# A change to a kernel

A Trainium2 kernel in raw Bass. Each change is traced through the code before it is run; then its result is given, and at the end why.

## The inputs

From the reference program:

~~~python
D_MODEL = 1024
BATCH = 1
SEQ = 512
DEPTH = 1
EPS = 1e-6
HG_HEADS = 8
HG_DK = 128
HG_DV = D_MODEL // HG_HEADS
HG_KW = HG_HEADS * HG_DK
HG_VW = HG_HEADS * HG_DV
HG_CHUNK = 32
CONV_WIDTH = D_MODEL
CONV_K = 31
IN_SIZES = (HG_KW, HG_KW, HG_VW, HG_VW, CONV_WIDTH, CONV_WIDTH, D_MODEL, D_MODEL)
IN_SPLITS = tuple(int(s) for s in np.cumsum(IN_SIZES)[:-1])
N_IN = sum(IN_SIZES)
PEER_HEADS = 8
PEER_NKEYS = 128
PEER_EXPERTS = PEER_NKEYS * PEER_NKEYS
PEER_DQ = 256
PEER_TOPK = 16
PEER_BLOCK = 128
DEPTH_2 = 2
N_MIXERS = 3
HEAD_DIM = 64
BLOCK = 128
D_FF = 4 * D_MODEL
A_HEADS = D_MODEL // HEAD_DIM
A_GROUPS = ((128, 1, 6), (512, 4, 5), (2048, 16, 5))
B_HEADS = D_MODEL // (2 * HEAD_DIM)
C_HEADS = D_MODEL // HEAD_DIM
C_KV_HEADS = 4
C_GROUP = C_HEADS // C_KV_HEADS
GRID_W = 64
ROPE_THETA = 10000.0
AXIS_ROPE_DIM = HEAD_DIM // 2
NUM_BUCKETS = 32
REL_MAX_DISTANCE = 1024
REL_BIAS_HEADS = A_HEADS
_drawn_inputs = setup_inputs
def setup_inputs(seed=0):
    out = dict(first_inputs(seed))
    for name, value in second_inputs(seed + 1).items():
        if name != "x":
            out[name + "_2"] = value
    return out
def setup_inputs(seed=0):
    import zlib
    import numpy as np
    out = dict(_drawn_inputs(seed))
    spreads = {}
    factors = {'ada_b': 2.876,
     'norm1_g': 6.731,
     'hg_norm_g': 8.0,
     'conv_b': 7.927,
     'conv_ln_g': 8.0,
     'conv_ln_b': 8.0,
     'norm2_g': 6.133,
     'norm_mix_g_2': 4.848,
     'norm_final_g_2': 8.237,
     'b_lambda_2': 4.903,
     'b_subln_g_2': 46.441,
     'norm_mlp_g_2': 3.424}
    for name, (base, spread) in spreads.items():
        noise = np.random.default_rng([zlib.crc32(name.encode()), seed]).standard_normal(out[name].shape)
        drawn = base * np.exp(spread * noise) if base else spread * noise
        out[name] = jnp.asarray(drawn.astype(out[name].dtype))
    for name, factor in factors.items():
        out[name] = (out[name] * factor).astype(out[name].dtype)
    return out
~~~

## The kernel

This version passes the check below. Parts that the changes do not touch are left out, as marked.

~~~python
import itertools
from contextlib import ExitStack, contextmanager
import numpy as np
import concourse.bass as bass
from concourse import mybir
from concourse.alu_op_type import AluOpType as ALU
P = 128
T = 512
D = 1024
KT = D // P
TT = T // P
EPS = 1e-6
HEADS = 8
CONV_K = 31
LEVELS = (64, 32, 16, 8, 4, 2, 1)
PEER_HEADS, NKEYS, TOPK = 8, 128, 16
SLOTS = PEER_HEADS * TOPK
# ... lines 18 to 23 stand in the diff
ORDER = (3, 0, 1, 2)
FIRST, HOT, BETWEEN = 24, 24, 12
U_BUFS, V_BUFS = 5, 4
LAMBDA_INIT = 0.8 - 0.6 * float(np.exp(-0.3))
NEG = -1.0e30
LOWEST = -3.0e38
STRIP = T + (TT - 1) * P
RING = 4
BANKS = 4
Q_ADA1, Q_HEADS, Q_GATES, Q_WA, Q_WB, Q_WOUT, Q_WQ, Q_PEER = 0, 2, 6, 10, 11, 12, 13, 15
Q_QKV_A, Q_WO_A, Q_MLP_A = 47, 50, 51
Q_QKV_B, Q_WO_B, Q_MLP_B, Q_END = 59, 62, 63, 71
# ... lines 36 to 45 left out
RS_HEAD, RS_LN, RS_B = 1, 9, 15
SPLIT_NORM = {0: 0, 1: 1, 3: 2, 4: 3, 5: 4, 6: 5}
# ... lines 48 to 53 stand in the diff
    def value(self):
        v = self.count
# ... lines 56 to 58 left out
    def mark(self, ins):
        ins.then_inc(self.sem, 1)
        self.count += 1
    def wait(self):
        self.eng.wait_ge(self.sem, self.value())
    def done(self, ins):
        self.mark(ins)
        self.wait()
# ... lines 67 to 72 left out
    def loop(self, n, per):
        at = self.count
        with self.eng.Fori(0, n) as i:
            self.regs.append((i, per))
            yield i
            self.regs.pop()
        assert self.count - at == per, (self.count - at, per)
        self.count = at + n * per
def build(nc, panels, xT, cols, consts, lmask, keysT, oh, rel, blam, ada_rest, u_rows, v_rows, outT, gdram, adram, btab, strips_dram):
# ... lines 82 to 84 left out
    AX = mybir.AxisListType
    v_, s_, g_, t_ = nc.vector, nc.scalar, nc.gpsimd, nc.tensor
    ctx = ExitStack()
    with ctx:
        def sb(name, shape, dt=F32):
# ... lines 90 to 95 left out
        def sem(name):
            return ctx.enter_context(nc.semaphore(name))
        ps = ctx.enter_context(nc.psum_tensor("ps", [P, 8, 512], F32))
# ... lines 99 to 103 left out
        uT, uT_r = both("uT", [P, KT, T])
        ring, ring_r = both("ring", [P, RING, KT, P])
        high_w = sb("high_w", [P, RING, KT, P], F32R)
        sq, sq_r = both("sq", [P, KT, T])
        st = sb("st", [P, 4, T])
        ms, sr, rt, rstd = (st[:, n, :] for n in range(4))
# ... lines 110 to 112 left out
        between_r = sb("between", [P, 19968 - 4 * KT * T], F32R)
        part_x = sb("part_x", [P, KT, T], F32R)
        sb("rest", [P, 27520 - 19968 - KT * T])
# ... lines 116 to 120 left out
        ident, iota = cst[:, 0:P], cst[:, P:2 * P]
        def view(at, *shape):
            n = int(np.prod(shape))
            a = arena[:, at:at + n]
            if len(shape) == 1:
                return a
            names = "abcd"[:len(shape)]
            return a.rearrange("p (" + " ".join(names) + ") -> p " + " ".join(names),
                               **{names[k]: shape[k] for k in range(1, len(shape))})
        og, cv, sga, sgb = (view(4096 * n, KT, T) for n in range(4))
        og_r, cv_r, sga_r = parts[:3]
        at = 4096
# ... lines 133 to 196 left out
        qT, kT = (view(4096 * n, KT, T) for n in range(2))
        qT_r, kT_r = parts[:2]
        vtok = view(8192, TT, D)
        pb = view(12288, 2, 2, TT, T)
# ... lines 201 to 210 stand in the diff
        nm = sb("nm", [P, 4, TT])
        rz = sb("rz", [P, 2, TT])
        zt = sb("zt", [P, 4, TT])
# ... lines 214 to 219 left out
        w_slot = [sem(f"w_slot{i}") for i in range(RING)]
        hi_ready, lo_ready = sem("hi_ready"), sem("lo_ready")
        gemm_done = sem("gemm_done")
        bank_free = [sem(f"bank_free{i}") for i in range(BANKS)]
# ... lines 224 to 227 left out
        dve_step, ones_set = sem("dve_step"), sem("ones_set")
# ... lines 229 to 233 left out
        strips_out = sem("strips_out")
# ... lines 235 to 239 left out
        lvl_done, lvl_evac, v_free = sem("lvl_done"), sem("lvl_evac"), sem("v_free")
        o_copied, osq_ready, og_ready = sem("o_copied"), sem("osq_ready"), sem("og_ready")
# ... lines 242 to 248 left out
        hot_ready, gmm_done, g_evac = (sem(n) for n in ("hot_ready", "gmm_done", "g_evac"))
# ... lines 250 to 257 left out
        vt_done, vt_sb = sem("vt_done"), sem("vt_sb")
# ... lines 259 to 271 stand in the diff
        out_done, carried = sem("out_done"), sem("carried")
# ... lines 273 to 316 left out
        def _(pe):
# ... lines 318 to 594 left out
            def attention(s, r, q_qkv, q_wo):
# ... lines 596 to 600 left out
                def token_major(j):
                    pe.wait_ge(bank_free[j % BANKS], 2 * (q_qkv + 2) + j // BANKS + 1)
                    if 8 * s + j >= 2:
                        pe.wait_ge(vt_sb, 8 * s + j - 1)
                    for tt in range(TT):
                        last = t_.transpose(ps[:, 4 + j % 2, tt * P:(tt + 1) * P], vf[:, j % 2, tt * P:(tt + 1) * P], ident)
                    last.then_inc(vt_done, 1)
                for j in range(8):
                    panel(q_qkv + 2, j, (uT_r, sq_r))
                    if j:
                        token_major(j - 1)
                token_major(7)
# ... lines 613 to 627 stand in the diff
                    for hh in range(2):
                        own = slice(64 * hh, 64 * hh + 64)
                        t_.matmul(ps[:, (2 * qt + hh) % BANKS, :], qT[own, n, qt * P:(qt + 1) * P], kT[own, n, :],
                                  start=True, stop=True).then_inc(a["lg_done"], 1)
                def turn(par, src, u, qt):
                    pe.wait_ge(a["pn_ready"], u * 4 + (qt + 1))
                    pe.wait_ge(a["pt_ready"], u * 4 + (qt + 1))
                    for kt in range(TT):
                        last = t_.transpose(ps[:, 4 + qt % 2, kt * P:(kt + 1) * P],
                                            pb[:, par, src, qt, kt * P:(kt + 1) * P], ident)
                    last.then_inc(a["tr_done"], 1)
                def weighted(n, par, hh, u, kt):
# ... lines 640 to 659 stand in the diff
                    if u:
                        pe.wait_ge(b_out, u)
                    for qt in range(TT):
                        last = t_.matmul(ps[:, 7, qt:qt + 1], sq[:, 0, qt * P:(qt + 1) * P], ones[:, 0:1], start=True, stop=True)
                    last.then_inc(stat_done, 1)
                def spread_b(u):
                    pe.wait_ge(rs_sqrt, u + RS_B + 1)
                    for qt in range(TT):
                        last = t_.matmul(ps[:, 7, qt * P:(qt + 1) * P], norm_b[:, 2, qt:qt + 1].to_broadcast([P, P]), ident,
                                         start=True, stop=True)
                    last.then_inc(b_spread, 1)
                def round_b(n):
                    for p in range(TT):
# ... lines 673 to 679 left out
                        for qt in ((), (0,), (1, 2), (3,))[p]:
                            turn(n % 2, 0, n, qt)
                        if p == 2 and n >= 2:
                            spread_b(n - 2)
                    if n == B_HEADS - 1:
# ... lines 685 to 702 stand in the diff
                                             start=True, stop=True)
                    last.then_inc(alb_done, 1)
# ... lines 705 to 727 left out
        def _(act):
# ... lines 729 to 835 left out
            def head(h, hh, q8, ahead, before=True, last=False):
# ... lines 837 to 862 left out
                for n in range(7):
# ... lines 864 to 873 left out
                    s_.activation(db[:, n % 2, :], db[:, n % 2, :], ACT.Exp).then_inc(e_ready, 1)
# ... lines 875 to 880 left out
                if not (isinstance(h, int) and h == HEADS - 1):
# ... lines 882 to 890 stand in the diff
            value_copy(Q_HEADS, 2)
            head(0, 0, Q_HEADS, 2, before=False)
            make_strips(0)
            with act.Fori(0, HEADS // 2 - 2) as i:
# ... lines 895 to 1094 left out
                down(e + 1)
                last_before(5 if s == 1 else 7, e + 2)
# ... lines 1097 to 1104 stand in the diff
                    s_.activation(vtok[:, :, j * P:(j + 1) * P], ps[:, 4 + j % 2, :].rearrange("p (a b) -> p a b", a=TT),
                                  ACT.Copy).then_inc(vt_sb, 1)
                for j in range(24):
# ... lines 1108 to 1110 left out
                        root(RS_NORM[2 if s == 0 else 5], 3 if s == 0 else 6)
                    if j == 1 and s == 0:
# ... lines 1113 to 1119 stand in the diff
                        token_major(j - 17)
                token_major(7)
                def exp(n, par, hh, qt, e=None):
                    act.wait_ge(a["nm_ready"], n * 8 + ((4 * hh + qt if e is None else e) + 1))
                    s_.activation(pb[:, par, hh, qt, :], pb[:, par, hh, qt, :], ACT.Exp, bias=nm[:, 2 * par + hh, qt:qt + 1], scale=-1.0,
                                  accum_out=zt[:, 2 * par + hh, qt:qt + 1]).then_inc(a["p_ready"], 1)
                def turned(to, u, qt):
# ... lines 1127 to 1142 stand in the diff
                    act.wait_ge(a["o_ready"], u + 2)
                    act.wait_ge(stat_done, u + RS_B)
                    s_.activation(sq[:, 0, :], sq[:, 1 + u % 2, :], ACT.Square).then_inc(bsq_ready, 1)
                def high_b(u):
                    act.wait_ge(b_out, u + 1)
                    s_.activation(kT_r[:, u, :], act_out[:, 0, :], ACT.Copy).then_inc(b_high, 1)
                def round_b(n):
                    more = n + 1 < B_HEADS
                    for e in range(2 * TT):
                        if more:
                            exp(n + 1, (n + 1) % 2, e % 2, e // 2, e)
                            if e >= 6 and n + 3 < B_HEADS:
                                strips(2 * n + 6 + e % 2, e % 2)
                        if e == TT - 1 and n:
                            copied_b(n - 1)
                        if e >= TT - 1 and e < 2 * TT - 1:
# ... lines 1159 to 1194 stand in the diff
                else:
                    strips(2, 0)
                    strips(3, 1)
# ... lines 1198 to 1216 left out
        def _(ve):
# ... lines 1218 to 1222 left out
            def carry_waits():
                ve.sem_inc(carried, 1)
# ... lines 1225 to 1672 left out
            S.wait()
            down(0, q + GROUPS - 1, 3)
            norms_2_3()
            def attention(s, q_qkv):
                a = att[s]
                if s:
                    rsqrt(RS_NORM[5], D)
# ... lines 1680 to 1693 stand in the diff
                            S.mark(v_.scalar_tensor_tensor(out=hT[:, k, :], in0=hT[:, k, :], scalar=col("final", k), in1=sr[:],
# ... lines 1695 to 1728 stand in the diff
                    S.done(v_.reciprocal(rz[:, 1, :], z[1]))
                    S.mark(v_.scalar_tensor_tensor(out=zeps[:, n, :], in0=z[0], scalar=EPS, in1=z[0], op0=ALU.mult, op1=ALU.mult))
                    S.done(v_.scalar_tensor_tensor(out=rz[:, 0, :], in0=z[0], scalar=lamc[:, 3:4], in1=rz[:, 1, :],
                                                   op0=ALU.mult, op1=ALU.mult))
                def combine_b(n, qt):
                    v_.scalar_tensor_tensor(out=pb[:, n % 2, 0, qt, :], in0=pb[:, n % 2, 1, qt, :], scalar=rz[:, 0, qt:qt + 1],
                                            in1=pb[:, n % 2, 0, qt, :], op0=ALU.mult, op1=ALU.add).then_inc(a["pn_ready"], 1)
# ... lines 1736 to 1758 left out
                def round_b(n):
                    for e in range(2 * TT):
                        if n + 1 < B_HEADS:
                            if e < 2:
                                strip_wait(n + 1, e)
# ... lines 1764 to 1770 left out
                            root_b(n - 2)
# ... lines 1772 to 1790 stand in the diff
                    S.done(v_.tensor_tensor(gm[:, 1, :], wg[:, 0, :], wg[:, 1, :], ALU.add))
                    S.done(v_.tensor_tensor(gm[:, 1, :], gm[:, 1, :], wg[:, 2, :], ALU.add))
                    S.done(v_.reciprocal(gm[:, 2, :], gm[:, 1, :]))
# ... lines 1794 to 1808 stand in the diff
                    ve.wait_ge(o_high, KT)
                    v_.tensor_tensor(qT_r[:, 7, :], qT[:, 7, :], kT_r[:, 7, :], ALU.subtract).then_inc(a["oT_ready"], 1)
                else:
                    for e in range(2 * TT):
                        if e < 2:
                            strip_wait(0, e)
# ... lines 1815 to 1831 left out
            norm(7, lambda k: col("final2", k))
# ... lines 1833 to 1839 stand in the diff
            for s in (f_ready, lvl_evac, o_copied, att[1]["o_ready"]):
                po.sem_inc(s, 1)
            def low(i, j):
                po.wait_ge(hi_ready, i * RING + (j + 1))
                g_.tensor_tensor(ring_r[:, j], ring[:, j], high_w[:, j], ALU.subtract).then_inc(lo_ready, 1)
            def second_attention():
# ... lines 1846 to 1892 stand in the diff
            at_b = 8 * (Q_WO_B - Q_HEADS) // RING
            at_gates = 8 * (Q_GATES - Q_HEADS) // RING
            with po.Fori(0, at_gates) as i:
# ... lines 1896 to 1899 left out
            for k in range(KT):
                for j in range(RING):
                    if j == 2:
                        po.wait_ge(og_high, k + 1)
                        g_.tensor_tensor(og_r[:, k, :], og[:, k, :], sq_r[:, k, :], ALU.subtract).then_inc(og_low, 1)
# ... lines 1905 to 1929 left out
            for n in range(16 * GROUPS):
                low(at_peer + n // RING, n % RING)
                if n == 14:
                    po.wait_ge(expert_ready, 1)
# ... lines 1934 to 1938 left out
                        gather_v(k)
# ... lines 1940 to 1956 stand in the diff
            low(at_b, RING - 1)
            with po.Fori(0, N_SPLIT // RING - at_b - 1) as i:
                for j in range(RING):
# ... lines 1960 to 1997 left out
    s_, t_ = np.arange(P)[:, None], np.arange(P)[None, :]
# ... lines 1999 to 2009 left out
    h0 = 0
    for g, (win, dil, nh) in enumerate(A_GROUPS):
# ... lines 2012 to 2028 left out
        args.append(nc.dram_tensor(name, a.shape, mybir.dt.from_np(a.dtype), kind="ExternalInput").ap())
# ... lines 2030 to 2032 left out
    btab = nc.dram_tensor("btab", [2, A_HEADS, 1024], F32, kind="Internal").ap()
    strips_dram = nc.dram_tensor("strips_dram", [2 * A_HEADS, P, STRIP], F32, kind="Internal").ap()
# ... lines 2035 to 2039 left out
~~~

## The check

Each version is built for the chip and then run in the instruction-level simulator with its race detector on. The run must end, and the outputs must be finite and agree with the reference within bounds. A version can fail by a data race, a semaphore race, a deadlock, NaN or inf, wrong values, a read of memory that it has not written, or a refusal by the build. The simulator fills memory that was never written with NaN and refuses most reads of bytes that still belong to an earlier tile. The race detector takes semaphore waits and drains, with what follows from them, as order. Queue order serves between TensorE's matmuls and transposes, except in the row-tile case below; on another engine it does not order a compute instruction's write after an earlier compute instruction's read, whatever the distance. It also counts as data races, when nothing orders them, two engines on one PSUM bank and 32-partition quadrant, reads included; two matmuls from different row tiles of one tiling mode into one bank and quadrant; and two Pool instructions in which different Q7 cores both read or both write the same 16 partitions, the cores being counted from each operand's start partition. A wait on an engine's compute instruction covers its earlier compute instructions. Most reads of SBUF or PSUM bytes last written under another tensor's name are refused, padding included.

## Change 1, to the kernel above

~~~diff
--- before.py
+++ after.py
@@ -18,6 +18,9 @@
 A_HEADS = 16
 A_GROUPS = ((128, 1, 6), (512, 4, 5), (2048, 16, 5))
 B_HEADS = 8
+CLASSES = 4
+NEAR = A_GROUPS[0][2] // 2
+PAIRS_A = A_HEADS // 2
 GROUPS = 16
 DENSE = T - P
 DENSE_TILES = DENSE // P
@@ -48,6 +51,14 @@
 FOLDED = (3, 4, 5, 6)
 SUMMED = {1: 0, 2: 6, 4: 20, 5: 27, 6: 34, 7: 41}
 SQUARED = {0: 0, 1: 8, 2: 16, 4: 32, 5: 40, 6: 48, 7: 56}
+def keys_of(n, qt):
+    return range(max(0, qt - 1), min(TT, qt + 2)) if n < NEAR else range(qt, qt + 1)
+def by_class(x):
+    return x.rearrange("p (i r) -> p r i", r=CLASSES)
+def classes(x):
+    return x.rearrange("p (r i) -> p r i", r=CLASSES)
+def copies_a(n, e):
+    return 8 * n + e + 1 if n < NEAR else 8 * NEAR + 2 * (n - NEAR) + e % 2 + 1
 class Steps:
     def __init__(self, eng, sem):
         self.eng, self.sem, self.count, self.regs = eng, sem, 0, []
@@ -201,10 +212,8 @@
         strip = view(20480, 2, STRIP)
         strip_b = [strip, sq[:].rearrange("p a b -> p (a b)")[:, 3 * T:3 * T + 2 * STRIP].rearrange("p (a b) -> p a b", a=2)]
         pt = view(22272, 2, TT, T)
-        staged_0 = [between_r[:, T * n:T * n + T] for n in range(6)]
-        staged_in = [[uT_r[:, n, :] for n in range(6)], [uT_r[:, 6, :], uT_r[:, 7, :]] + [sq_r[:, n, :] for n in range(3, 7)]]
         vf = view(22272, 2, T)
-        vs = view(26368, 2, TT, P)
+        near_spare = view(26368, T)
         zs = slot[:, :, 0:A_HEADS * TT].rearrange("p a (b c) -> p a b c", c=TT)
         wg = sb("wg", [P, 3, TT])
         gm = sb("gm", [P, 4, TT])
@@ -259,13 +268,14 @@
         v_copied, v_turned = sem("v_copied"), sem("v_turned")
         g_in = [sem(f"g_in{i}") for i in range(2)]
         hid_ready = [sem(f"hid_ready{i}") for i in range(3)]
-        strip_in = [[sem(f"strip_in{s}{i}") for i in range(2 + 2 * s)] for s in range(2)]
+        strip_in = [[sem(f"strip_in{s}{i}") for i in range(4)] for s in range(2)]
         att = []
         for s in range(2):
             att.append({n: sem(f"{n}_{s}") for n in (
-                "staged", "lg_done", "nm_ready", "p_ready", "pn_ready", "tr_done", "pt_ready", "av_done",
-                "o_ready", "oT_ready", "lse", "v_staged", "zeroed")})
+                "lg_done", "nm_ready", "p_ready", "pn_ready", "tr_done", "pt_ready", "av_done",
+                "o_ready", "oT_ready", "lse")})
         al_ready, alb_done, weighed = sem("al_ready"), sem("alb_done"), sem("weighed")
+        near_lse, near_rows = sem("near_lse"), sem("near_rows")
         o_high, b_spread = sem("o_high"), sem("b_spread")
         b_high, b_out = sem("b_high"), sem("b_out")
         bsq_ready = sem("bsq_ready")
@@ -613,15 +623,68 @@
                 pe.wait_ge(vt_sb, 8 * s + 8)
                 for b in range(BANKS):
                     pe.wait_ge(bank_free[b], 2 * (q_qkv + 3))
-                def logit(n, par, hh, qt):
-                    if qt == 0:
-                        pe.wait_ge(a["staged"], n * 10 + (5 * hh + 5))
-                    if not (isinstance(n, int) and n * 8 + 4 * hh + qt < 4):
-                        pe.wait_ge(a["nm_ready"], n * 8 + (4 * hh + qt - 3))
-                    to = staged_0 if isinstance(n, int) and n == 0 else staged_in[par]
-                    q2, k2, kl = to[hh], to[2 + hh], to[4 + hh]
-                    t_.matmul(ps[:, qt, :], q2[:, qt * P:(qt + 1) * P], k2, start=True, stop=False)
-                    t_.matmul(ps[:, qt, :], q2[:, qt * P:(qt + 1) * P], kl, start=False, stop=True).then_inc(a["lg_done"], 1)
+                def logit_out(n, qt, hh):
+                    if n < NEAR:
+                        return ps[:, (2 * qt + hh) % BANKS, 0:P * len(keys_of(n, qt))]
+                    return ps[:, 2 * ((n + 1) % 2) + hh, qt * P:(qt + 1) * P]
+                def logits_a(n, qt):
+                    free = 8 * n + 2 * qt - 2 if n < NEAR else 8 * NEAR - 2 if n == NEAR else 8 * (n - 1)
+                    if free > 0:
+                        pe.wait_ge(a["nm_ready"], free)
+                    keys = keys_of(n, qt)
+                    for hh in range(2):
+                        own = slice(64 * hh, 64 * hh + 64)
+                        t_.matmul(logit_out(n, qt, hh), qT[own, n, qt * P:(qt + 1) * P], kT[own, n, keys[0] * P:(keys[-1] + 1) * P],
+                                  start=True, stop=True).then_inc(a["lg_done"], 1)
+                def turn_a(n, e):
+                    qt, hh = e // 2, e % 2
+                    pe.wait_ge(a["pn_ready"], 8 * n + e + 1)
+                    if n < NEAR:
+                        if 8 * n + e >= 2:
+                            pe.wait_ge(a["pt_ready"], 8 * n + e - 1)
+                    elif qt == 0:
+                        pe.wait_ge(a["pt_ready"], copies_a(n - 1, 6 + hh))
+                    for i in range(len(keys_of(n, qt))):
+                        to = i if n < NEAR else qt
+                        last = t_.transpose(ps[:, 4 + hh, to * P:(to + 1) * P], pb[:, n % 2, hh, qt, i * P:(i + 1) * P], ident)
+                    if n < NEAR or qt == TT - 1:
+                        last.then_inc(a["tr_done"], 1)
+                def weighted_a(n, hh):
+                    pe.wait_ge(a["pt_ready"], copies_a(n, 6 + hh))
+                    if n:
+                        pe.wait_ge(a["o_ready"], 2 * n + hh - 1)
+                    for qt in range(TT):
+                        keys = keys_of(n, qt)
+                        for kt in keys:
+                            last = t_.matmul(ps[:, 6 + hh, qt * P:(qt + 1) * P], vtok[:, kt, n * P:(n + 1) * P],
+                                             pt[:, hh, kt if n < NEAR else 0, qt * P:(qt + 1) * P],
+                                             start=(kt == keys[0]), stop=(kt == keys[-1]))
+                    last.then_inc(a["av_done"], 1)
+                def round_a(m):
+                    near = m + 1 < NEAR
+                    if m + 1 <= NEAR:
+                        for qt in range(2 if near else TT):
+                            logits_a(m + 1, qt)
+                    if m:
+                        weighted_a(m - 1, 0)
+                    if near:
+                        logits_a(m + 1, 2)
+                    if m:
+                        weighted_a(m - 1, 1)
+                    if near:
+                        logits_a(m + 1, 3)
+                    elif m + 2 < PAIRS_A:
+                        for qt in range(TT):
+                            logits_a(m + 2, qt)
+                    if m == PAIRS_A - 2:
+                        pe.wait_ge(near_lse, 7)
+                        pe.wait_ge(a["nm_ready"], 8 * m + 8)
+                        for qt in range(TT):
+                            last = t_.matmul(ps[:, 2, qt * P:(qt + 1) * P], gm[:, 2, qt:qt + 1].to_broadcast([P, P]), ident,
+                                             start=True, stop=True)
+                        last.then_inc(near_rows, 1)
+                    for e in range(8):
+                        turn_a(m, e)
                 def two_logits(n, qt):
                     if n or qt >= 2:
                         pe.wait_ge(a["nm_ready"], 8 * n + 2 * qt - 2)
@@ -640,20 +703,10 @@
                     if kt == 0:
                         pe.wait_ge(a["pt_ready"], u * 4 + 6)
                         pe.wait_ge(a["o_ready"], u * 1 + 1)
-                        if s == 0:
-                            pe.wait_ge(a["v_staged"], n * 1 + 1)
-                    ins = t_.matmul(ps[:, 6 + (hh if s == 0 else 0), :], vtok[:, kt, n * P:(n + 1) * P] if s else vs[:, par, kt, :],
-                                    pt[:, hh if s == 0 else par, kt, :],
+                    ins = t_.matmul(ps[:, 6, :], vtok[:, kt, n * P:(n + 1) * P], pt[:, par, kt, :],
                                     start=(kt == 0), stop=(kt == TT - 1))
                     if kt == TT - 1:
                         ins.then_inc(a["av_done"], 1)
-                def quarters(i, c, more=True, before=True):
-                    for qt in range(TT):
-                        if more:
-                            logit(i * 2 + (c + 1) // 2, (c + 1) // 2 % 2, (c + 1) % 2, qt)
-                        if before:
-                            weighted(i * 2 + (c - 1) // 2, (c - 1) // 2 % 2, (c - 1) % 2, i * 4 + (c - 1), qt)
-                        turn(c // 2 % 2, c % 2, i * 4 + c, qt)
                 def bstat(u):
                     pe.wait_ge(rs_ms, u + RS_B)
                     pe.wait_ge(bsq_ready, u + 1)
@@ -685,18 +738,13 @@
                         bstat(n - 1)
                 if s == 0:
                     for qt in range(TT):
-                        logit(0, 0, 0, qt)
-                    quarters(0, 0, before=False)
-                    with pe.Fori(0, 3) as i:
-                        for c in range(1, 5):
-                            quarters(i, c)
-                    quarters(3, 1)
-                    quarters(3, 2)
-                    quarters(3, 3, more=False)
-                    for kt in range(TT):
-                        weighted(7, 1, 1, 15, kt)
+                        logits_a(0, qt)
+                    for m in range(PAIRS_A):
+                        round_a(m)
+                    for hh in range(2):
+                        weighted_a(PAIRS_A - 1, hh)
                     pe.wait_ge(al_ready, 1)
-                    pe.wait_ge(a["o_ready"], 18)
+                    pe.wait_ge(a["o_ready"], A_HEADS)
                     for g in range(3):
                         for qt in range(TT):
                             last = t_.matmul(ps[:, 5 + g, qt * P:(qt + 1) * P], wg[:, g, qt:qt + 1].to_broadcast([P, P]), ident,
@@ -882,9 +930,12 @@
                     ada_load(h, 4)
                     ada_load(h, 5)
             def make_strips(c):
-                act.dma_start(strips_dram[8 * c:8 * c + 8],
-                              bass.AP(tensor=btab.tensor, offset=8 * 1024 * c + P - 1, ap=[[1024, 8], [-1, P], [1, STRIP]]))\
-                   .then_inc(strips_out, 16)
+                for first, last in ((0, 2 * NEAR), (2 * NEAR, 8)) if c == 0 else ((8 * c, 8 * c + 8),):
+                    near = first < 2 * NEAR or first >= A_HEADS
+                    step, zero = (1, P - 1) if near else (CLASSES, T - 1)
+                    act.dma_start(strips_dram[first:last],
+                                  bass.AP(tensor=btab.tensor, offset=1024 * first + zero, ap=[[1024, last - first], [-step, P], [1, STRIP]]))\
+                       .then_inc(strips_out, 16)
             act.wait_ge(tab_dram, 16)
             ada_load(0, 0)
             ada_load(0, 1)
@@ -1097,8 +1148,8 @@
             def attention(s, r, q_qkv):
                 a = att[s]
                 def strips(u, hh):
-                    to, landed = (strip, strip_in[0][hh]) if s == 0 else (strip_b[u // 2 % 2], strip_in[1][u % 4])
-                    at = slice(u + s * A_HEADS, u + s * A_HEADS + 1) if isinstance(u, int) else bass.ds(u, 1)
+                    to, landed = strip_b[u // 2 % 2], strip_in[s][u % 4]
+                    at = slice(u + s * A_HEADS, u + s * A_HEADS + 1)
                     act.dma_start(to[:, hh:hh + 1, :], strips_dram[at].rearrange("u p y -> p u y")).then_inc(landed, 16)
                 def token_major(j):
                     act.wait_ge(vt_done, 8 * s + j + 1)
@@ -1113,7 +1164,7 @@
                         root(RS_NORM[3], 4)
                     if j == 2:
                         if s == 0:
-                            act.wait_ge(strips_out, 64)
+                            act.wait_ge(strips_out, 80)
                         strips(0, 0)
                         strips(1, 1)
                     if j > 16:
@@ -1127,16 +1178,56 @@
                     act.wait_ge(a["tr_done"], u * 4 + (qt + 1))
                     s_.activation(pt[:, to, :, qt * P:(qt + 1) * P],
                                   ps[:, 4 + qt % 2, :].rearrange("p (a b) -> p a b", a=TT), ACT.Copy).then_inc(a["pt_ready"], 1)
-                def exps(n, par, hh, more=True):
-                    for qt in range(TT):
-                        exp(n, par, hh, qt)
+                def exp_a(n, e):
+                    par, hh, qt = n % 2, e % 2, e // 2
+                    own = pb[:, par, hh, qt, 0:P * len(keys_of(n, qt))]
+                    act.wait_ge(a["nm_ready"], 8 * n + e + 1)
+                    s_.activation(own, own, ACT.Exp, bias=nm[:, 2 * par + hh, qt:qt + 1], scale=-1.0,
+                                  accum_out=zt[:, 2 * par + hh, qt:qt + 1]).then_inc(a["p_ready"], 1)
+                def turned_a(n, e):
+                    qt, hh = e // 2, e % 2
+                    act.wait_ge(a["tr_done"], copies_a(n, e))
+                    keys = keys_of(n, qt)
+                    if n < NEAR:
+                        s_.activation(pt[:, hh, keys[0]:keys[-1] + 1, qt * P:(qt + 1) * P],
+                                      ps[:, 4 + hh, 0:P * len(keys)].rearrange("p (a b) -> p a b", b=P), ACT.Copy).then_inc(a["pt_ready"], 1)
+                    else:
+                        s_.activation(pt[:, hh, 0, :], ps[:, 4 + hh, :], ACT.Copy).then_inc(a["pt_ready"], 1)
+                def out_a(n, hh):
+                    act.wait_ge(a["av_done"], 2 * n + hh + 1)
+                    rows = slice(64 * hh, 64 * hh + 64)
+                    to, of = qT[rows, n, :], ps[rows, 6 + hh, :]
+                    if n >= NEAR:
+                        to, of = by_class(to), classes(of)
+                    s_.activation(to, of, ACT.Copy).then_inc(a["o_ready"], 1)
+                def near_step(m):
+                    near = slice(0, 2 * NEAR)
+                    if m == 3:
+                        act.wait_ge(near_lse, 1)
+                        s_.activation(zs[:, 2, near], zs[:, 1, near], ACT.Ln).then_inc(near_lse, 1)
+                    elif m == 4:
+                        act.wait_ge(near_lse, 3)
+                        s_.activation(zs[:, 1, near], zs[:, 0, near], ACT.Exp).then_inc(near_lse, 1)
+                    elif m == 5:
+                        act.wait_ge(near_lse, 5)
+                        s_.activation(gm[:, 3, :], wg[:, 0, :], ACT.Ln, scale=1.0 / (2 * NEAR)).then_inc(near_lse, 1)
+                def round_a(m):
+                    more = m + 1 < PAIRS_A
                     if more:
-                        strips(n * 2 + (hh + 2), hh)
-                def out_a(n, hh, u):
-                    act.wait_ge(a["av_done"], u * 1 + 1)
-                    rows = slice(64 * hh, 64 * hh + 64)
-                    s_.activation(qT[rows, bass.ds(n, 1), :] if not isinstance(n, int) else qT[rows, n:n + 1, :],
-                                  ps[rows, 6 + hh, :], ACT.Copy).then_inc(a["o_ready"], 1)
+                        for e in range(4):
+                            exp_a(m + 1, e)
+                    if m:
+                        out_a(m - 1, 0)
+                        out_a(m - 1, 1)
+                    near_step(m)
+                    for e in range(8) if m < NEAR else range(6, 8):
+                        turned_a(m, e)
+                    if more:
+                        for e in range(4, 8):
+                            exp_a(m + 1, e)
+                    if m + 3 < PAIRS_A:
+                        for hh in range(2):
+                            strips(2 * m + 6 + hh, hh)
                 def copied_b(u):
                     act.wait_ge(a["av_done"], u + 1)
                     s_.activation(sq[:, 1 + u % 2, :], ps[:, 6, :], ACT.Copy).then_inc(a["o_ready"], 1)
@@ -1159,36 +1250,24 @@
                             turned(n % 2, n, e - TT + 1)
                         if e == 2 * TT - 1 and n >= 2:
                             high_b(n - 2)
-                def quarters(i, c, more=True, fetch_more=True, old=True):
-                    n, u = i * 2 + c // 2, i * 4 + c
-                    for qt in range(TT):
-                        if more:
-                            exp(i * 2 + (c + 1) // 2, (c + 1) // 2 % 2, (c + 1) % 2, qt)
-                        if qt == 0 and old:
-                            out_a(i * 2 + (c - 2) // 2, c % 2, i * 4 + (c - 2))
-                        turned(c % 2, u, qt)
-                    if more and fetch_more:
-                        strips(i * 4 + (c + 3), (c + 1) % 2)
                 for b in range(BANKS):
                     act.wait_ge(bank_free[b], 2 * (q_qkv + 3))
                 act.wait_ge(vt_sb, 8 * s + 8)
                 if s == 0:
-                    exps(0, 0, 0)
-                    quarters(0, 0, old=False)
-                    quarters(0, 1, old=False)
-                    with act.Fori(0, 2) as i:
-                        for c in range(2, 6):
-                            quarters(i, c)
-                    for c in range(2, 6):
-                        quarters(2, c, fetch_more=c < 5)
-                    quarters(3, 2, fetch_more=False)
-                    quarters(3, 3, more=False)
+                    strips(2, 0)
+                    strips(3, 1)
+                    for e in range(8):
+                        exp_a(0, e)
+                    strips(4, 0)
+                    strips(5, 1)
+                    for m in range(PAIRS_A):
+                        round_a(m)
                     act.wait_ge(a["lse"], 1)
-                    s_.activation(zs[:, 2], zs[:, 1], ACT.Ln).then_inc(a["lse"], 1)
-                    out_a(7, 0, 14)
+                    s_.activation(zs[:, 2, 2 * NEAR:A_HEADS], zs[:, 1, 2 * NEAR:A_HEADS], ACT.Ln).then_inc(a["lse"], 1)
+                    out_a(PAIRS_A - 1, 0)
                     act.wait_ge(a["lse"], 3)
-                    s_.activation(zs[:, 1], zs[:, 0], ACT.Exp).then_inc(a["lse"], 1)
-                    out_a(7, 1, 15)
+                    s_.activation(zs[:, 1, 2 * NEAR - 1:A_HEADS], zs[:, 0, 2 * NEAR - 1:A_HEADS], ACT.Exp).then_inc(a["lse"], 1)
+                    out_a(PAIRS_A - 1, 1)
                     for k in range(KT):
                         act.wait_ge(weighed, k + 1)
                         s_.activation(kT_r[:, k, :], qT[:, k, :], ACT.Copy).then_inc(o_high, 1)
@@ -1680,14 +1759,16 @@
                 for j in range(24):
                     taken(q_qkv, j)
                     bank = ps[:, j % BANKS, :]
+                    turned_to = (qT, kT, vf)[j // 8][:, j % 8 if j < 16 else j % 2, :]
+                    root_row = rstd[:]
+                    if s == 0 and j % 8 >= NEAR:
+                        turned_to, bank, root_row = classes(turned_to), by_class(bank), by_class(root_row)
                     if j < 8:
-                        ins = v_.scalar_tensor_tensor(out=qT[:, j, :], in0=bank, scalar=-0.125, in1=rstd[:], op0=ALU.mult, op1=ALU.mult)
-                    elif j < 16:
-                        ins = v_.tensor_tensor(kT[:, j - 8, :], bank, rstd[:], ALU.mult)
+                        ins = v_.scalar_tensor_tensor(out=turned_to, in0=bank, scalar=-0.125, in1=root_row, op0=ALU.mult, op1=ALU.mult)
                     else:
                         if j >= 18:
                             ve.wait_ge(vt_done, 8 * s + j - 17)
-                        ins = v_.tensor_tensor(vf[:, j % 2, :], bank, rstd[:], ALU.mult)
+                        ins = v_.tensor_tensor(turned_to, bank, root_row, ALU.mult)
                     ins.then_inc(bank_free[j % BANKS], 1)
                     if s == 0 and j == 7:
                         for k in range(KT):
@@ -1695,34 +1776,79 @@
                                                            op0=ALU.mult, op1=ALU.mult))
                         S.wait()
                 def strip_wait(n, hh):
-                    if s:
-                        ve.wait_ge(strip_in[1][2 * (n % 2) + hh], 16 * (n // 2 + 1))
-                    else:
-                        ve.wait_ge(strip_in[0][hh], n * 16 + 16)
+                    ve.wait_ge(strip_in[s][2 * (n % 2) + hh], 16 * (n // 2 + 1))
                 def unit(n, par, hh, qt, e=None):
                     e = 4 * hh + qt if e is None else e
                     ve.wait_ge(a["lg_done"], n * 8 + (e + 1))
                     carry_waits()
                     v_.tensor_tensor_reduce(out=pb[:, par, hh, qt, :], in0=ps[:, e % BANKS, :],
-                                            in1=(strip_b[par] if s else strip)[:, hh, P * (3 - qt):P * (3 - qt) + T], scale=1.0, scalar=-LOWEST,
+                                            in1=strip_b[par][:, hh, P * (3 - qt):P * (3 - qt) + T], scale=1.0, scalar=-LOWEST,
                                             op0=ALU.add, op1=ALU.min,
                                             accum_out=nm[:, 2 * par + hh, qt:qt + 1]).then_inc(a["nm_ready"], 1)
-                def scale(n, par, hh, qt):
-                    ve.wait_ge(a["p_ready"], n * 8 + (4 * hh + qt + 1))
-                    S.done(v_.reciprocal(rz[:, hh, qt:qt + 1], zt[:, 2 * par + hh, qt:qt + 1]))
-                    v_.tensor_scalar(pb[:, par, hh, qt, :], pb[:, par, hh, qt, :], rz[:, hh, qt:qt + 1], None,
-                                     ALU.mult).then_inc(a["pn_ready"], 1)
-                def head_a(n, par, hh):
-                    strip_wait(n, hh)
-                    for qt in range(TT):
-                        unit(n, par, hh, qt)
-                        if qt:
-                            scale(n, par, hh, qt - 1)
-                    scale(n, par, hh, TT - 1)
-                    h = n * 2 + hh
-                    sl = slice(h, h + 1) if isinstance(h, int) else bass.ds(h, 1)
-                    S.mark(v_.tensor_scalar(zs[:, 0, sl, :], nm[:, 2 * par + hh, :].unsqueeze(1), -1.0, None, ALU.mult))
-                    S.mark(v_.tensor_copy(zs[:, 1, sl, :], zt[:, 2 * par + hh, :].unsqueeze(1)))
+                def unit_a(n, e):
+                    par, hh, qt = n % 2, e % 2, e // 2
+                    keys = keys_of(n, qt)
+                    if n < NEAR:
+                        logits = ps[:, e % BANKS, 0:P * len(keys)]
+                        at = P * (3 - qt + keys[0])
+                        bias = strip_b[par][:, hh, at:at + P * len(keys)]
+                    else:
+                        logits = ps[:, 2 * ((n + 1) % 2) + hh, qt * P:(qt + 1) * P]
+                        bias = by_class(strip_b[par][:, hh, 0:T])[:, 0, :]
+                    if n >= 2 and e == 0:
+                        ve.wait_ge(a["tr_done"], copies_a(n - 2, 7))
+                        S.wait()
+                    ve.wait_ge(a["lg_done"], 8 * n + (e + 1 if n < NEAR else 7 + hh))
+                    carry_waits()
+                    v_.tensor_tensor_reduce(out=pb[:, par, hh, qt, 0:P * len(keys)], in0=logits, in1=bias, scale=1.0, scalar=-LOWEST,
+                                            op0=ALU.add, op1=ALU.min,
+                                            accum_out=nm[:, 2 * par + hh, qt:qt + 1]).then_inc(a["nm_ready"], 1)
+                def scales_a(n):
+                    both_heads = slice(2 * (n % 2), 2 * (n % 2) + 2)
+                    ve.wait_ge(a["p_ready"], 8 * n + 8)
+                    S.done(v_.reciprocal(rz[:], zt[:, both_heads, :]))
+                    for e in range(8):
+                        hh, qt = e % 2, e // 2
+                        own = pb[:, n % 2, hh, qt, 0:P * len(keys_of(n, qt))]
+                        v_.tensor_scalar(own, own, rz[:, hh, qt:qt + 1], None, ALU.mult).then_inc(a["pn_ready"], 1)
+                    S.mark(v_.tensor_scalar(zs[:, 0, 2 * n:2 * n + 2, :], nm[:, both_heads, :], -1.0, None, ALU.mult))
+                    S.mark(v_.tensor_copy(zs[:, 1, 2 * n:2 * n + 2, :], zt[:, both_heads, :]))
+                def near_step(m):
+                    near = 2 * NEAR
+                    if m == 2:
+                        S.wait()
+                        ve.sem_inc(near_lse, 1)
+                    elif m == 3:
+                        ve.wait_ge(near_lse, 2)
+                        S.done(v_.tensor_tensor(zs[:, 0, 0:near], zs[:, 0, 0:near], zs[:, 2, 0:near], ALU.add))
+                        S.done(v_.tensor_reduce(gm[:, 0, :], zs[:, 0, 0:near].rearrange("p h q -> p q h"), AX.X, ALU.max))
+                        v_.tensor_tensor(zs[:, 0, 0:near], zs[:, 0, 0:near], gm[:, 0, :].unsqueeze(1).broadcast_to([P, near, TT]),
+                                         ALU.subtract).then_inc(near_lse, 1)
+                    elif m == 4:
+                        ve.wait_ge(near_lse, 4)
+                        v_.tensor_reduce(wg[:, 0, :], zs[:, 1, 0:near].rearrange("p h q -> p q h"), AX.X, ALU.add).then_inc(near_lse, 1)
+                    elif m == 5:
+                        ve.wait_ge(near_lse, 6)
+                        v_.tensor_tensor(gm[:, 2, :], gm[:, 0, :], gm[:, 3, :], ALU.add).then_inc(near_lse, 1)
+                    elif m == 6:
+                        ve.wait_ge(near_rows, 1)
+                        rows = by_class(ps[:, 2, :])
+                        for r in range(CLASSES):
+                            carry_waits()
+                            S.mark(v_.tensor_tensor_reduce(out=near_spare[:, r * P:(r + 1) * P], in0=rows[:, r, :], in1=ident, scale=1.0, scalar=0.0,
+                                                           op0=ALU.mult, op1=ALU.add, accum_out=zs[:, 0, near - 1, r:r + 1]))
+                def round_a(m):
+                    more = m + 1 < PAIRS_A
+                    if more:
+                        for hh in range(2):
+                            strip_wait(m + 1, hh)
+                        for e in range(4):
+                            unit_a(m + 1, e)
+                    scales_a(m)
+                    if more:
+                        for e in range(4, 8):
+                            unit_a(m + 1, e)
+                    near_step(m)
                 def ratio_b(n):
                     z = [zt[:, 2 * (n % 2) + hh, :] for hh in range(2)]
                     ve.wait_ge(a["p_ready"], 8 * n + 8)
@@ -1772,19 +1898,25 @@
                         if e == 2 * TT - 1 and n >= 2:
                             out_b(n - 2)
                 if s == 0:
-                    with S.loop(4, 4 * 6) as i:
-                        for par in range(2):
-                            for hh in range(2):
-                                head_a(i * 2 + par, par, hh)
+                    for hh in range(2):
+                        strip_wait(0, hh)
+                    for e in range(8):
+                        unit_a(0, e)
+                    for m in range(PAIRS_A):
+                        round_a(m)
                     S.wait()
                     ve.sem_inc(a["lse"], 1)
                     ve.wait_ge(a["lse"], 2)
-                    S.done(v_.tensor_tensor(zs[:, 0], zs[:, 0], zs[:, 2], ALU.add))
-                    S.done(v_.tensor_reduce(gm[:, 0, :], zs[:, 0].rearrange("p h q -> p q h"), AX.X, ALU.max))
-                    v_.tensor_tensor(zs[:, 0], zs[:, 0], gm[:, 0, :].unsqueeze(1).broadcast_to([P, A_HEADS, TT]), ALU.subtract).then_inc(a["lse"], 1)
+                    near = 2 * NEAR
+                    far, rest = slice(near, A_HEADS), slice(near - 1, A_HEADS)
+                    S.done(v_.tensor_tensor(zs[:, 0, far], zs[:, 0, far], zs[:, 2, far], ALU.add))
+                    S.done(v_.tensor_reduce(gm[:, 0, :], zs[:, 0, rest].rearrange("p h q -> p q h"), AX.X, ALU.max))
+                    v_.tensor_tensor(zs[:, 0, rest], zs[:, 0, rest], gm[:, 0, :].unsqueeze(1).broadcast_to([P, A_HEADS - near + 1, TT]),
+                                     ALU.subtract).then_inc(a["lse"], 1)
                     ve.wait_ge(a["lse"], 4)
-                    h0 = 0
-                    for g, (_, _, nh) in enumerate(A_GROUPS):
+                    S.done(v_.tensor_copy(wg[:, 0, :], zs[:, 1, near - 1, :]))
+                    h0 = near
+                    for g, (_, _, nh) in list(enumerate(A_GROUPS))[1:]:
                         S.done(v_.tensor_reduce(wg[:, g, :], zs[:, 1, h0:h0 + nh, :].rearrange("p h q -> p q h"), AX.X, ALU.add))
                         S.done(v_.tensor_scalar(wg[:, g, :], wg[:, g, :], 1.0 / nh, None, ALU.mult))
                         h0 += nh
@@ -1794,15 +1926,15 @@
                     S.done(v_.tensor_scalar(gm[:, 2, :], gm[:, 2, :], float(len(A_GROUPS)), None, ALU.mult))
                     v_.tensor_tensor(wg[:], wg[:], gm[:, 2, :].unsqueeze(1).broadcast_to([P, 3, TT]), ALU.mult).then_inc(al_ready, 1)
                     ve.wait_ge(alb_done, 1)
-                    ve.wait_ge(a["o_ready"], 18)
+                    ve.wait_ge(a["o_ready"], A_HEADS)
                     group_of = [g for g, (_, _, nh) in enumerate(A_GROUPS) for _ in range(nh)]
                     for k in range(KT):
                         g0, g1 = group_of[2 * k], group_of[2 * k + 1]
-                        if g0 == g1:
-                            v_.tensor_tensor(qT[:, k, :], qT[:, k, :], ps[:, 5 + g0, :], ALU.mult).then_inc(weighed, 1)
-                        else:
-                            v_.tensor_tensor(qT[0:64, k, :], qT[0:64, k, :], ps[0:64, 5 + g0, :], ALU.mult)
-                            v_.tensor_tensor(qT[64:P, k, :], qT[64:P, k, :], ps[64:P, 5 + g1, :], ALU.mult).then_inc(weighed, 1)
+                        pieces = ((slice(0, P), g0),) if g0 == g1 else ((slice(0, 64), g0), (slice(64, P), g1))
+                        for rows, g in pieces:
+                            own = by_class(qT[rows, k, :])
+                            last = v_.tensor_tensor(own, own, classes(ps[rows, 5 + g, :]), ALU.mult)
+                        last.then_inc(weighed, 1)
                         if k:
                             ve.wait_ge(o_high, k)
                             v_.tensor_tensor(qT_r[:, k - 1, :], qT[:, k - 1, :], kT_r[:, k - 1, :], ALU.subtract).then_inc(a["oT_ready"], 1)
@@ -1833,7 +1965,7 @@
         @block.gpsimd
         def _(po):
             po.sem_inc(g_evac, 1)
-            for s in (v_free, og_ready, gmm_done, att[0]["pt_ready"], att[1]["pt_ready"], att[0]["o_ready"]):
+            for s in (v_free, og_ready, gmm_done, att[1]["pt_ready"]):
                 po.sem_inc(s, 2)
             for s in bank_free:
                 po.sem_inc(s, 4)
@@ -1846,47 +1978,6 @@
                 a = att[1]
                 for u in range(B_HEADS):
                     low_b(a, u)
-            def first_attention():
-                a = att[0]
-                for b in range(BANKS):
-                    po.wait_ge(bank_free[b], 2 * Q_WO_A)
-                po.wait_ge(vt_sb, 8)
-                stage_v(a, 0)
-                po.wait_ge(lo_ready, 8 * (Q_WO_A - Q_HEADS) + RING - 1)
-                stage_halves(a, 1)
-                stage_v(a, 1)
-                for n in range(6):
-                    po.wait_ge(a["lg_done"], 8 * n + 8)
-                    stage_halves(a, n + 2)
-                    po.wait_ge(a["av_done"], 2 * n + 2)
-                    stage_v(a, n + 2)
-            def stage_halves(a, n):
-                q0, q1, k0, k1, kl0, kl1 = staged_in[n % 2] if n else staged_0
-                rows = slice(0, 64), slice(64, P)
-                done = 10 * n
-                def staged(ins):
-                    ins.then_inc(a["staged"], 1)
-                    po.wait_ge(a["staged"], done)
-                if n:
-                    po.wait_ge(a["v_staged"], n)
-                for hh in range(2):
-                    own, other = rows[hh], rows[1 - hh]
-                    q2, k2, kl = (q0, q1)[hh], (k0, k1)[hh], (kl0, kl1)[hh]
-                    if n < 3:
-                        g_.tensor_tensor(kl[other, :], kT[other, n, :], kT[other, n, :], ALU.subtract).then_inc(a["zeroed"], 1)
-                        po.wait_ge(a["zeroed"], 2 * n + hh + 1)
-                    done += 1
-                    staged(g_.tensor_copy(q2[own, :], qT[own, n, :]))
-                    done += 1
-                    staged(g_.tensor_copy(k2[own, :], kT[own, n, :]))
-                    done += 1
-                    staged(g_.tensor_copy(k2[other, :], kT[own, n, :]))
-                    done += 1
-                    staged(g_.tensor_tensor(q2[other, :], qT[own, n, :], q2[own, :], ALU.subtract))
-                    done += 1
-                    staged(g_.tensor_tensor(kl[own, :], kT[own, n, :], k2[own, :], ALU.subtract))
-            def stage_v(a, n):
-                g_.tensor_copy(vs[:, n % 2], vtok[:, :, n * P:(n + 1) * P]).then_inc(a["v_staged"], 1)
             def low_b(a, u):
                 po.wait_ge(b_high, u + 1)
                 g_.tensor_tensor(qT_r[:, u, :], act_out[:, 0, :], kT_r[:, u, :], ALU.subtract).then_inc(a["oT_ready"], 1)
@@ -1940,17 +2031,9 @@
             with po.Fori(0, at_a - at_peer - 16 * GROUPS // RING) as i:
                 for j in range(RING):
                     low(i + (at_peer + 16 * GROUPS // RING), j)
-            for j in range(RING - 1):
-                low(at_a, j)
-                if j == 0:
-                    po.wait_ge(lo_ready, 8 * (Q_WO_A - Q_HEADS) + 1)
-                    po.wait_ge(bank_free[0], 2 * Q_QKV_A + 3)
-                    stage_halves(att[0], 0)
-            first_attention()
-            low(at_a, RING - 1)
-            with po.Fori(0, at_b - at_a - 1) as i:
+            with po.Fori(0, at_b - at_a) as i:
                 for j in range(RING):
-                    low(i + (at_a + 1), j)
+                    low(i + at_a, j)
             for j in range(RING - 1):
                 low(at_b, j)
             second_attention()
~~~

### Trace

1. Hunks in order.
 - Constants: NEAR = 6//2 = 3, PAIRS_A = 8, CLASSES = 4. Helpers `keys_of`, `by_class`, `classes`, `copies_a`.
 - Views: the staged halves and `vs` go, `near_spare` (512 words at 26368) comes.
 - Semaphores: `strip_in[0]` has four; `staged`, `v_staged`, `zeroed` go; `near_lse`, `near_rows` come.
 - PE: `logits_a`, `turn_a`, `weighted_a`, `round_a`; banks 0-3 logits, 4-5 transposes, 6-7 outputs, bank 2 for `near_rows`.
 - ACT: split `make_strips`, `strips_out` 64 to 80, new exp, copy and output rounds.
 - DVE: class-ordered QKV evacuation, `unit_a`, `scales_a`, `near_step`, weighting by class.
 - Pool: staging and two initial increments removed, `low` loop merged.

2. Logit banks. Near pairs use `(2 * qt + hh) % BANKS`, waiting for nm_ready 8n+2qt-2. For n=1, qt=0 this is 6: pair 0 units e=4,5, the last readers of banks 0,1. Pair 3 uses banks 0,1 and waits for 22 = 16+6, again e=5 of pair 2. Pair 4 uses banks 2,3 with 24; pair 5 uses 0,1 with 32; pair 7 uses 0,1 with 48. Do two row tiles share a bank? hh=0 always has an even bank and hh=1 an odd one, so no. A far unit waits for lg_done 8n+7+hh, which is the qt=3 matmul of its own bank, so PE is finished there.

3. Transposes and copies. Near: turn e waits for pt_ready 8n+e-1, the copy two turns back in that bank. With the initial two increments gone, the count is exact. Far: tr_done rises twice per pair; `copies_a(3, 6)` = 25, `copies_a(7, 7)` = 34. Pair 3's first turns wait for 23 and 24. `pt[:, hh]` is single-buffered: ACT runs `out_a(m - 1, ...)`, which waits for av_done, before `turned_a(m, e)`. `weighted_a` waits for o_ready 2n+hh-1, the evacuation of the previous pair from the same bank. The total is 16, matching `A_HEADS`.

4. Reuse of pb, nm, zt. `unit_a(n, 0)` for n>=2 waits for tr_done of pair n-2 and `S.wait()`. The transposes waited for pn_ready, so the DVE scales and ACT exps of that pair are done; the S wait covers the zs copies that read nm and zt. ACT's next zt write follows a later nm_ready.

5. Is `rz` rewritten while the previous pair's scales still read it? Up to m=6 the tr_done wait in `unit_a(m + 1, 0)` covers pair m-1. At m=7 there is no next unit. `scales_a(7)` waits for p_ready 64; in ACT's round 6, `exp_a(7, 4..7)` stands behind `turned_a(6, 7)`, which waited for tr_done of pair 6, and its turns waited for pn_ready 56. The last reads are therefore ordered.

6. Strips. Pair 0 goes to `strip`; pair 1 to the sq half, issued after all four bank_free waits, so the QKV panels have read `sq_r`. Pair 2 follows `exp_a(0, 7)`, hence nm_ready 8. Round m loads pair m+3 after `exp_a(m + 1, 7)`, whose strip shares the buffer. Semaphore u%4 gets 16 per load; `16 * (n // 2 + 1)` agrees: pair 7 expects 64. Only one load per semaphore is in flight.

7. Strip contents. Before, the index was 127-p+y, with y at 128(3-qt)+key, so 511+k-q. Far: 511-4p+y, read at y=4i, so 511+4(i-p), correct within a class. The unused tail reaches 511+895=1406, into the next head's row; for head 15 that is row 16 of btab's 32, in bounds. That row's write stands in left-out lines; the shown wait is `tab_dram` 16, and the tail is never used. DMA count: two for c=0 plus three is 5, so 80.

8. Layout. For j%8 >= 3, q, k and v go out as (r i) from token 4i+r, with `root_row` permuted likewise. Far `vtok[:, kt]` is class kt, and pt column block qt meets kt=qt. `out_a` writes back by_class from classes, so qT is in token order. Near keys qt-1..qt+1 cover any distance up to 128; whether the masks for dilations 4 and 16 lie within a class rests on left-out lines, and a relative table fits it.

9. near_lse chain. DVE m=2: 1; ACT m=3: 2; DVE: 3; ACT m=4: 4; DVE: 5; ACT m=5: 6; DVE: 7; PE m=6 waits for 7. One increment is due at a time, so no wait can be met by another increment. PE also waits for nm_ready 56, so pair 6 has left bank 2; pair 7 uses 0,1. The broadcast of gm2 against ident gives the row value at each token; by_class and the diagonal sum give token 4p+r at partition p, column r. The log-mean over six heads enters as head 5 of the final group, without another 1/nh. The final gm0 write follows the `near_rows` wait, which follows near_lse 7, so the earlier gm0 read is done.

10. Deadlock trial, m=3. DVE's step waits for near_lse 2; ACT gives it after `exp_a(4, 3)` (DVE units already issued) and `out_a(2, 1)`. PE has `weighted_a(2, 1)` before `logits_a(5)`, and pt of pair 2 was copied in ACT's round 2. No cycle. In round 5, `logits_a(7)` needs nm_ready 48, all pair 5 units from DVE's round 4. Round 6 PE waits for DVE's round 5, which needs only ACT's round 5 and PE's `weighted_a(4, ...)`.

11. Weighting and tail. Banks 5-7 are rewritten after pt_ready 34 and o_ready 16. The mixed pair 5 splits at partition 64 in both operands; `weighed` is on the last instruction, covering the first. `classes` of the PSUM row matches by_class of qT. near_spare ends at 26880 of 27520, and nothing reads it. Pool's `low` covers at_a to at_b-1 once each. Engine operands are ordinary: one PSUM input per DVE instruction, which the Trainium skill on PSUM allows.

12. No fault follows from the printed lines. The riskiest new access is the rz rewrite at m=7, closed by `act.wait_ge(a["tr_done"], copies_a(n, e))` ahead of the last exps. The remaining doubt is the unseen btab mask and fill. A pass is forecast.

Verdict before the run: it passes the check (chance of passing: 80 in 100).

### Result

The version passed the check. It also gave the right result on a Trainium2 chip.

## Why change 1 passed

A near version failed with a data race:

~~~text
RaceCondition: Single-core race (core 0)
WRITE(nm) without proper synchronization with prior op READ(nm) which is DVE instruction #2926, but this WRITE is only synchronized with DVE instructions through #2925.
Prior Instruction I-23127 : DVE TensorScalarPtr out=[dt.float32@slot_set+32:[[384, 128], [1, 8]]] in=[dt.float32@nm_set:[[16, 128], [1, 8]], -1] op0=AluOpType.mult reverse0=False op1=AluOpType.bypass reverse1=False apply_transpose=False is_tensor_scalar_addr=False is_scalar_tensor_tensor=False is_tensor_tensor_scan=False negate_second_output=False  update:S[dve_step]++1
[cut]
~~~

From that version to this one:

~~~diff
--- before.py
+++ after.py
@@ -214,4 +214,5 @@
         pt = view(22272, 2, TT, T)
         vf = view(22272, 2, T)
+        near_spare = view(26368, T)
         zs = slot[:, :, 0:A_HEADS * TT].rearrange("p a (b c) -> p a b c", c=TT)
         wg = sb("wg", [P, 3, TT])
@@ -1797,4 +1798,5 @@
                     if n >= 2 and e == 0:
                         ve.wait_ge(a["tr_done"], copies_a(n - 2, 7))
+                        S.wait()
                     ve.wait_ge(a["lg_done"], 8 * n + (e + 1 if n < NEAR else 7 + hh))
                     carry_waits()
@@ -1834,5 +1836,5 @@
                         for r in range(CLASSES):
                             carry_waits()
-                            S.mark(v_.tensor_tensor_reduce(out=vf[:, 0, r * P:(r + 1) * P], in0=rows[:, r, :], in1=ident, scale=1.0, scalar=0.0,
+                            S.mark(v_.tensor_tensor_reduce(out=near_spare[:, r * P:(r + 1) * P], in0=rows[:, r, :], in1=ident, scale=1.0, scalar=0.0,
                                                            op0=ALU.mult, op1=ALU.add, accum_out=zs[:, 0, near - 1, r:r + 1]))
                 def round_a(m):
~~~

The easiest place to break is the reuse of `nm` two pairs later (`zt` is rewritten by ACT only after the `nm_ready` of a later DVE instruction, which covers its readers). `scales_a(n)` ends with two marked `zs` copies reading `nm` and `zt`, after its last `pn_ready` increment. `unit_a(n + 2, 0)` rewrites `nm`. Its `ve.wait_ge(a["tr_done"], copies_a(n - 2, 7))` reaches back through PE's turns only to the last scale. The added `S.wait()` reaches the `zs` copies.

The near version lacks that line. Its message fits: READ(nm) is #2926, a multiply by -1 into `slot_set+32`, while the write is ordered only through #2925, likely the last scale. With `nm_set` at offset 0 and 8 elements per pair, `+32` likely means pair 4, so the write is likely `unit_a(6, 0)`; the message cuts off the writer.

Earlier pairs were covered otherwise: pairs 2 and 3 by `logits_a` waiting for `nm_ready` 14 and 22, pairs 4 and 5 by `S.wait()` and `S.done` in `near_step(2)` and `near_step(3)`. `near_step(4)` has neither.

The deciding rule, stated by the check and shown by the message: DVE queue order does not order a write after an earlier read.

`near_spare` fixes a separate hazard: `vf` and `pt` both start at 22272. The printed error does not concern it; its own failure is not run.

The trace in hindsight. The forecast was right. Step 4 decided it: it pairs the `tr_done` wait with `S.wait()` and says the latter "covers the zs copies that read nm and zt", the very read in the message. The closing step ranked the `rz` rewrite as riskiest, whereas the near version broke on `nm`; the `rz` argument itself holds (`pn_ready` 56, `tr_done` 32). Step 11 did not mention that `vf` shares `pt`'s words. Steps 7 and 8 rested on the left-out fill and masks of `btab`; the simulator pass and the separate correct chip result settle that doubt for these inputs.

To carry over. When a buffer is rewritten every second round on one non-TensorE engine, check that the wait reaches the last reader of the old contents, including bookkeeping copies issued after the increment that other engines see.
